# A change to a kernel

A Trainium2 kernel in Tile. Each change is traced through the code before it is run; then its result is given, and at the end why.

## The inputs

From the reference program:

~~~python
D_MODEL = 1024
BATCH = 1
SEQ = 512
DEPTH = 2
MLSTM_HEADS = 4
MLSTM_QK_DIM = 64
MLSTM_V_DIM = 128
MLSTM_QK_W = MLSTM_HEADS * MLSTM_QK_DIM
MLSTM_W = MLSTM_HEADS * MLSTM_V_DIM
MLSTM_CHUNK = 128
QK_CONV = 4
FORGET_BIAS = 3.0
ATTN_HEADS = 8
ATTN_KV_HEADS = 2
ATTN_HEAD_DIM = 64
ATTN_W = ATTN_HEADS * ATTN_HEAD_DIM
ATTN_KV_W = ATTN_KV_HEADS * ATTN_HEAD_DIM
WINDOW = 128
ROPE_THETA = 10000.0
MIX_W = MLSTM_W + ATTN_W
SPLITS = (MLSTM_QK_W, MLSTM_QK_W, MLSTM_W, MLSTM_W, 2 * MLSTM_HEADS, ATTN_W, ATTN_KV_W, ATTN_KV_W)
IN_W = sum(SPLITS)
D_FF = 2816
FFN_CONV = 3
EPS = 1e-6
kernel_name = "hymba_mlstm_swa_sink_convffn"
_drawn_inputs = setup_inputs
def setup_inputs(seed: int = 0) -> dict:
    key = jax.random.key(seed)
    ks = jax.random.split(key, 20)
    f32 = jnp.float32
    nrm = lambda k, shape: jax.random.normal(k, shape, f32)
    return {
        "x": nrm(ks[0], (BATCH, SEQ, D_MODEL)),
        "g_pre_mix": 1.0 + 0.05 * nrm(ks[1], (DEPTH, D_MODEL)),
        "w_in": nrm(ks[2], (DEPTH, D_MODEL, IN_W)) * D_MODEL ** -0.5,
        "qk_conv_w": nrm(ks[3], (DEPTH, QK_CONV, 2 * MLSTM_QK_W)) * QK_CONV ** -0.5,
        "qk_conv_b": 0.02 * nrm(ks[4], (DEPTH, 2 * MLSTM_QK_W)),
        "gate_bias": jnp.concatenate([0.1 * nrm(ks[5], (DEPTH, MLSTM_HEADS)),
                                      FORGET_BIAS + 0.5 * nrm(ks[6], (DEPTH, MLSTM_HEADS))], axis=-1),
        "mh_norm_g": 1.0 + 0.05 * nrm(ks[7], (DEPTH, MLSTM_W)),
        "attn_sinks": 0.5 * nrm(ks[8], (DEPTH, ATTN_HEADS)),
        "w_out": nrm(ks[9], (DEPTH, MIX_W, D_MODEL)) * MIX_W ** -0.5,
        "g_post_mix": 1.0 + 0.05 * nrm(ks[10], (DEPTH, D_MODEL)),
        "g_pre_ffn": 1.0 + 0.05 * nrm(ks[11], (DEPTH, D_MODEL)),
        "w_up": nrm(ks[12], (DEPTH, D_MODEL, 2 * D_FF)) * D_MODEL ** -0.5,
        "ffn_conv_w": nrm(ks[13], (DEPTH, FFN_CONV, 2 * D_FF)) * FFN_CONV ** -0.5,
        "w_down": nrm(ks[14], (DEPTH, D_FF, D_MODEL)) * D_FF ** -0.5,
        "g_post_ffn": 1.0 + 0.05 * nrm(ks[15], (DEPTH, D_MODEL)),
    }
def setup_inputs(seed=0):
    import zlib
    import numpy as np
    out = dict(_drawn_inputs(seed))
    spreads = {}
    factors = {'attn_sinks': 2.728}
    for name, (base, spread) in spreads.items():
        noise = np.random.default_rng([zlib.crc32(name.encode()), seed]).standard_normal(out[name].shape)
        drawn = base * np.exp(spread * noise) if base else spread * noise
        out[name] = __import__('jax').numpy.asarray(drawn.astype(out[name].dtype))
    for name, factor in factors.items():
        out[name] = (out[name] * factor).astype(out[name].dtype)
    return out
~~~

## The kernel

This version passes the check below.

~~~python
import math
from contextlib import ExitStack
import concourse.bass as bass
import concourse.tile as tile
from concourse import mybir
from concourse._compat import with_exitstack
F32 = mybir.dt.float32
F32R = mybir.dt.float32r
BF16 = mybir.dt.bfloat16
U16 = mybir.dt.uint16
AF = mybir.ActivationFunctionType
ALU = mybir.AluOpType
L = 2
D = 1024
S = 512
NT = 4
DFF = 2816
NK2 = 11
NTAIL = 5
GF = (8, 3, 4, 6)
START = 36
MF = (3, 2, 3, 3, 2)
EPS = 1e-6
NEG = -1e30
SLOT = 1024
WRK = 520
VAW = 2088
C_ID = 0
C_TRI = 128
C_SEL = 256
C_K = 272
C_SUP = 272
C_SLO = 400
C_MCAU = 528
C_N = 656
P_QK = 0
P_FF = 20
P_SINK = 152
P_GB = 160
P_N = 168
@with_exitstack
def tile_hymba_trunk(ctx: ExitStack, tc, x, wch, wta, wtb, wout, wup, wdn, par, gv, mhg, cst, rope, out):
    nc = tc.nc
    NOSYNC = mybir.DependencyInfo(mybir.DependencyClass.NoSync, mybir.DependencyReason.DATA)
    def after(ins, prev):
        if prev is not None:
            tc.add_manual_dep(ins.ins, prev.ins.name, NOSYNC, reason="slots")
        return ins
    keep = ctx.enter_context(tc.tile_pool(name="keep", bufs=1))
    vp = ctx.enter_context(tc.tile_pool(name="vp", bufs=1))
    gp = ctx.enter_context(tc.tile_pool(name="gp", bufs=21))
    hp = ctx.enter_context(tc.tile_pool(name="hp", bufs=8))
    wp = ctx.enter_context(tc.tile_pool(name="wp", bufs=6))
    rp = ctx.enter_context(tc.tile_pool(name="rp", bufs=3))
    wk = ctx.enter_context(tc.tile_pool(name="wk", bufs=10))
    gbp = ctx.enter_context(tc.tile_pool(name="gbp", bufs=2))
    sp = ctx.enter_context(tc.tile_pool(name="sp", bufs=2))
    pp = ctx.enter_context(tc.tile_pool(name="pp", bufs=4, space=bass.MemoryType.PSUM))
    cnt = [0]
    def nm(s):
        cnt[0] += 1
        return f"{s}_{cnt[0]}"
    def slot(dt=F32, pool=None):
        pool = pool or gp
        if pool is gp:
            t = gp.tile([128, SLOT], dt, tag="g", name=nm("g"))
        elif pool is hp:
            t = hp.tile([128, 1024], dt, tag="h", name=nm("h"))
        else:
            t = wp.tile([128, 1024], dt, tag="w", name=nm("w"))
        return t
    def work(dt=F32):
        return wk.tile([128, WRK], dt, tag="wk", name=nm("wk"))
    def psum():
        return pp.tile([128, 512], F32, tag="aux", name=nm("aux"))
    def acc():
        return pp.tile([128, 512], F32, tag="acc", name=nm("acc"))
    def small(n, tag):
        return sp.tile([128, n], F32, tag=tag, name=nm(tag), bufs=1 if n >= 16 else 4)
    def wsplit(src, n, pool, gate=None, gate2=None):
        raw = rp.tile([128, 1024], F32, tag="raw", name=nm("raw"))
        nc.sync.dma_start(raw[:, :n], src)
        hi = slot(F32R, pool)
        lo = slot(F32R, pool)
        i = nc.scalar.activation(hi[:, :n], raw[:, :n], AF.Copy)
        after(i, gate)
        after(nc.vector.tensor_tensor(lo[:, :n], raw[:, :n], hi[:, :n].bitcast(F32), ALU.subtract), gate2)
        return (hi, lo), i
    newest = [None]
    def mm3(o, ls, rs, first, last):
        i = None
        for n, (a, b) in enumerate(((0, 0), (0, 1), (1, 0))):
            i = nc.tensor.matmul(o, ls[a], rs[b], start=first and n == 0, stop=last and n == 2)
        newest[0] = i
        return i
    def split_evac(ps, hi, lo):
        i = nc.scalar.activation(hi, ps, AF.Copy)
        return i, nc.vector.tensor_tensor(lo, ps, hi.bitcast(F32), ALU.subtract)
    cs = keep.tile([128, C_K], F32, name="cs")
    ident = cs[:, C_ID:C_ID + 128]
    tri = cs[:, C_TRI:C_TRI + 128]
    ones = tri[:, 127:128].to_broadcast([128, 128])
    identb = keep.tile([128, 128], BF16, name="identb")
    sup = keep.tile([128, 128], BF16, name="sup")
    slo = keep.tile([128, 128], BF16, name="slo")
    caub = keep.tile([128, 128], BF16, name="caub")
    def masks(gate):
        cm = slot()
        after(nc.gpsimd.dma_start(cm[:, 0:C_N - C_K], cst[:, C_K:C_N]), gate)
        nc.vector.tensor_copy(identb, ident)
        nc.vector.tensor_copy(sup, cm[:, C_SUP - C_K:C_SUP - C_K + 128])
        nc.vector.tensor_copy(slo, cm[:, C_SLO - C_K:C_SLO - C_K + 128])
        nc.vector.tensor_copy(caub, cm[:, C_MCAU - C_K:C_MCAU - C_K + 128])
    negs = keep.tile([128, 1], F32, name="negs")
    nc.gpsimd.memset(negs, NEG)
    neghalf = keep.tile([128, 4], F32, name="neghalf")
    nc.gpsimd.memset(neghalf, -0.5)
    gpk = keep.tile([128, 64], F32, name="gpk")
    ta = keep.tile([128, 80], F32, name="ta")
    nM = keep.tile([128, 64], F32, name="nM")
    for t, o in ((ta, 16), (ta, 48), (nM, 0), (nM, 32)):
        nc.gpsimd.memset(t[:, o:o + 16], 1.0)
    hi16 = keep.tile([128, 32], F32R, name="hi16")
    Cst = keep.tile([128, 2, 132], F32, name="Cst")
    xs = [keep.tile([128, D], F32, name=f"x{c}") for c in range(NT)]
    def xload(c, eng=nc.sync):
        eng.dma_start(xs[c], x[c * 128:(c + 1) * 128, :])
    def gload(l, i, eng=None, gate=None):
        g = gbp.tile([128, D], F32, tag="gb", name=nm("gb"))
        after((eng or nc.gpsimd).dma_start(g, gv[l, i:i + 1, :].to_broadcast([128, D])), gate)
        return g
    sq, st, ev = {}, {}, {}
    def prenorm_a(c, gb, gate=None):
        junk = wk.tile([128, 1024], BF16, tag="wk", name=nm("junk"))
        ss = small(1, "ss")
        sq[c] = nc.scalar.activation(junk, xs[c], AF.Square, scale=1.0 / 32, accum_out=ss)
        after(sq[c], gate)
        rs = small(1, "rs")
        nc.gpsimd.tensor_scalar(rs, ss, EPS, None, ALU.add)
        nc.gpsimd.tensor_tensor(rs, rs, neghalf[:, 0:1], ALU.pow)
        hs = []
        for hf in range(2):
            h = work()
            sl = slice(hf * 512, hf * 512 + 512)
            st[c] = nc.vector.scalar_tensor_tensor(h[:, :512], xs[c][:, sl], rs, gb[:, sl], ALU.mult, ALU.mult)
            hs.append(h)
        return hs
    def prenorm_b(c, hs, hT):
        for hf in range(2):
            ps = psum()
            for k in range(4):
                nc.tensor.transpose(ps[:, k * 128:(k + 1) * 128], hs[hf][:, k * 128:(k + 1) * 128], ident)
            q = [ps[:, j * 256:(j + 1) * 256].rearrange("p (k t) -> p k t", k=2) for j in range(2)]
            o = [[hT[a][2 * hf + j][:, :1024].rearrange("p (k t) -> p k t", k=2)[:, :, c * 128:(c + 1) * 128]
                  for j in range(2)] for a in range(2)]
            for j in range(2):
                i = nc.scalar.activation(o[0][j], q[j], AF.Copy)
            for j in range(2):
                ev[c] = i, nc.vector.tensor_tensor(o[1][j], q[j], o[0][j].bitcast(F32), ALU.subtract)
    def postnorm(c, p0, p1, gb, done=None):
        junk = wk.tile([128, 1024], BF16, tag="wk", name=nm("junk"))
        ss = small(2, "ss2")
        ts = []
        for hf, p in ((0, p0), (1, p1)):
            sl = slice(hf * 512, hf * 512 + 512)
            nc.scalar.activation(junk[:, sl], p[:, :512], AF.Square, scale=1.0 / 32, accum_out=ss[:, hf:hf + 1])
            t = work()
            nc.vector.tensor_tensor(t[:, :512], p[:, :512], gb[:, sl], ALU.mult)
            ts.append(t)
        rs = small(1, "rs")
        nc.gpsimd.tensor_scalar(rs, ss[:, 0:1], ss[:, 1:2], EPS, ALU.add, ALU.add)
        nc.gpsimd.tensor_tensor(rs, rs, neghalf[:, 0:1], ALU.pow)
        for hf in range(2):
            sl = slice(hf * 512, hf * 512 + 512)
            nc.vector.scalar_tensor_tensor(xs[c][:, sl], ts[hf][:, :512], rs, xs[c][:, sl], ALU.mult, ALU.add)
            if done is not None:
                nc.sync.dma_start(done[:, sl], xs[c][:, sl])
    def new_hT(pool):
        return [[slot(F32R, pool) for _ in range(4)] for _ in range(2)]
    def hTk(hT, k, t0=0, t1=S):
        return [hT[a][k // 2][:, (k % 2) * 512 + t0:(k % 2) * 512 + t1] for a in range(2)]
    def layer_consts(l, gate):
        pt = keep.tile([128, P_N], F32, tag=f"par{l}", name=f"par{l}")
        after(nc.gpsimd.dma_start(pt, par[l]), gate)
        gh = keep.tile([128, 512], F32, tag="gh", name=f"gh{l}")
        after(nc.gpsimd.dma_start(gh, mhg[l:l + 1, :].to_broadcast([128, 512])), gate)
        ns = keep.tile([128, 8], F32, tag=f"ns{l}", name=f"ns{l}")
        nc.gpsimd.tensor_scalar(ns, pt[:, P_SINK:P_SINK + 8], -1.0, None, ALU.mult)
        return pt, gh, ns
    class Filler:
        def __init__(self, *gens):
            self.gens = list(gens)
        def run(self, n=10 ** 6):
            while n > 0 and self.gens:
                try:
                    next(self.gens[0])
                    n -= 1
                except StopIteration:
                    self.gens.pop(0)
    def head_weights(l, units, gate, gate2=None):
        return [wsplit(wta[l, u], 784, wp if u < 2 else gp, gate, gate2)[0] for u in units]
    class Layer:
        pass
    def start_layer(l, gate, uA=None):
        y = Layer()
        y.l = l
        y.uA = uA or head_weights(l, range(4), gate)
        y.pt, y.gh, y.nsink = layer_consts(l, gate)
        rc = slot()
        after(nc.gpsimd.dma_start(rc[:, :1024], rope), gate)
        y.rcos, y.rsin = rc[:, 0:512], rc[:, 512:1024]
        y.avt = slot()[:, :512].rearrange("p (c d) -> p c d", c=4)
        va = vp.tile([128, VAW], F32, tag="va", name=nm("va"))
        y.vaug = [va[:, c * 516:c * 516 + 516].rearrange("p (h e) -> p h e", h=4) for c in range(NT)]
        for c in range(NT):
            after(nc.gpsimd.memset(y.vaug[c][:, :, 128:129], 1.0), gate)
        y.hps = {}
        y.gt = small(32, "gt")[:, :].rearrange("p (g h c) -> p g h c", g=2, h=4)
        return y
    def head(y, hT, c, us=range(4)):
        if 0 in us:
            y.hps[c] = acc()
        ps = y.hps[c]
        for u in us:
            for kq in range(2):
                k = 2 * u + kq
                w = [y.uA[u][a][:, kq * 392:kq * 392 + 392] for a in range(2)]
                mm3(ps[:, :392], hTk(hT, k, c * 128, c * 128 + 128), w, k == 0, k == 7)
        if 3 in us:
            nc.scalar.activation(y.avt[:, c], ps[:, 0:128], AF.Copy)
            nc.scalar.activation(
                y.vaug[c][:, 0:2, 0:128], ps[:, 136:392].rearrange("p (h e) -> p h e", h=2), AF.Copy)
            nc.vector.tensor_tensor(
                y.gt[:, :, :, c], ps[:, 128:136].rearrange("p (g h) -> p g h", g=2),
                y.pt[:, P_GB:P_GB + 8].rearrange("p (g h) -> p g h", g=2), ALU.add)
    def hc(ap):
        return ap.rearrange("p (h c) -> p h c", h=4)
    def gates(y, fill):
        gi = y.gt[:, 0].rearrange("p h c -> p (h c)")
        gf = y.gt[:, 1].rearrange("p h c -> p (h c)")
        e1 = small(16, "e1")
        nc.vector.scalar_tensor_tensor(e1, gf, -1.0, gf, ALU.mult, ALU.min)
        nc.scalar.activation(e1, e1, AF.Exp)
        nc.scalar.activation(e1, e1, AF.Ln, bias=1.0)
        lf = small(16, "lf")
        nc.vector.scalar_tensor_tensor(lf, gf, 0.0, e1, ALU.min, ALU.subtract)
        fill.run(GF[0])
        pg = psum()
        nc.tensor.matmul(pg[:, 0:16], tri, lf, start=True, stop=True)
        nc.tensor.matmul(pg[:, 16:32], ones, lf, start=True, stop=True)
        bb = small(32, "bb")
        nc.vector.tensor_copy(bb, pg[:, 0:32])
        av = ta[:, 64:80]
        nc.vector.tensor_tensor(av, gi, bb[:, 0:16], ALU.subtract)
        def split16(t, o, v, hi):
            nc.vector.tensor_copy(hi, v)
            nc.vector.tensor_copy(t[:, o:o + 16], hi.bitcast(F32))
            nc.vector.tensor_tensor(t[:, o + 32:o + 48], v, hi.bitcast(F32), ALU.subtract)
        split16(ta, 0, av, hi16[:, 0:16])
        fill.run(GF[1])
        pa = psum()
        nc.tensor.transpose(pa[0:16, 128:256], av, ident)
        nc.tensor.transpose(pa[0:64, 0:128], ta[:, 0:64], ident)
        aT = work()
        nc.vector.tensor_copy(aT[0:16, 0:128], pa[0:16, 128:256])
        nc.vector.tensor_tensor_scan(aT[0:16, 128:256], aT[0:16, 0:128], aT[0:16, 0:128], NEG, ALU.max, ALU.max)
        y.eT = sp.tile([64, 128], F32R, tag="eT", name=nm("eT"), bufs=1)
        nc.vector.tensor_copy(y.eT, pa[0:64, 0:128])
        fill.run(GF[2])
        pm = psum()
        nc.tensor.transpose(pm[:, 0:16], aT[0:16, 128:256], ident[0:16, 0:16])
        nc.tensor.matmul(pm[:, 16:32], aT[0:16, 255:256].to_broadcast([16, 128]), ident[0:16, 0:16], start=True, stop=True)
        am = small(32, "am")
        nc.vector.tensor_copy(am, pm[:, 0:32])
        mb = small(20, "mb")[:, :].rearrange("p (h c) -> p h c", h=4)
        nc.vector.memset(mb[:, :, 0:1], 0.0)
        for h in range(4):
            nc.vector.tensor_tensor_scan(
                mb[:, h, 1:5], am[:, 16 + 4 * h:20 + 4 * h], bb[:, 16 + 4 * h:20 + 4 * h], 0.0, ALU.max, ALU.add)
        m0 = mb[:, :, 0:4]
        ml = small(16, "ml")
        nc.vector.tensor_tensor(hc(ml), hc(am[:, 16:32]), m0, ALU.max)
        mt = small(16, "mt")
        nc.vector.tensor_tensor(hc(mt), hc(am[:, 0:16]), m0, ALU.max)
        nmt = small(16, "nmt")
        nc.vector.tensor_scalar(nmt, mt, -1.0, None, ALU.mult)
        split16(nM, 16, nmt, hi16[:, 16:32])
        nc.vector.tensor_tensor(hc(gpk[:, 0:16]), m0, hc(mt), ALU.subtract)
        nc.vector.tensor_tensor(gpk[:, 16:32], av, ml, ALU.subtract)
        nc.vector.tensor_tensor(hc(gpk[:, 32:48]), m0, hc(ml), ALU.subtract)
        nc.vector.scalar_tensor_tensor(gpk[:, 48:64], bb[:, 0:16], -1.0, mt, ALU.mult, ALU.subtract)
        gx = small(64, "gx")
        nc.scalar.activation(gx, gpk, AF.Exp)
        y.winter, y.wst, dec, y.flo = (hc(gx[:, 16 * i:16 * i + 16]) for i in range(4))
        y.decp = small(8, "decp")[:, :].rearrange("p (j c) -> p j c", j=2)
        for p in range(2):
            nc.vector.tensor_copy(
                y.decp[64 * p:64 * p + 64],
                dec[64 * p:64 * p + 64].rearrange("p (j q) c -> p j q c", q=2)[:, :, p, :])
        fill.run(GF[3])
        pn = psum()
        nc.tensor.transpose(pn[0:64, 0:128], nM, ident)
        y.nT = sp.tile([64, 128], F32, tag="nT", name=nm("nT"), bufs=1)
        nc.vector.tensor_copy(y.nT, pn[0:64, 0:128])
    def zchan(y, hT, j, done, mid=None):
        w = wsplit(wch[y.l, j], 1024, wp)[0]
        ps = acc()
        for k in range(8):
            mm3(ps, [w[a][:, k * 128:(k + 1) * 128] for a in range(2)], hTk(hT, k), k == 0, k == 7)
            if mid is not None and k == 4:
                mid()
            yield
        return done(ps)
    def rotary(y, ps, outs):
        r0 = work()
        nc.scalar.activation(r0[:, :512], ps, AF.Copy)
        r1 = work()
        for b in range(4):
            s = (b ^ 1) * 32
            nc.scalar.dma_start(r1[b * 32:b * 32 + 32, :512], r0[s:s + 32, :512])
        o = work()
        nc.vector.tensor_tensor(o[:, :512], ps, y.rcos, ALU.mult)
        def finish():
            nc.vector.tensor_tensor(r1[:, :512], r1[:, :512], y.rsin, ALU.mult)
            outs(o, r1)
        return finish
    def zchans(y, hT):
        y.qh = [slot(F32R) for _ in range(2)]
        y.ql = [slot(F32R) for _ in range(2)]
        k2 = slot()
        kk = [k2[:, 512 * p:512 * p + 512] for p in range(2)]
        y.kh, y.kl = slot(F32R), slot(F32R)
        def kdone(ps):
            def outs(o, r1):
                for p in range(2):
                    r, q = slice(64 * p, 64 * p + 64), slice(64 - 64 * p, 128 - 64 * p)
                    nc.vector.tensor_tensor(kk[p][r, :512], o[r, :512], r1[r, :512], ALU.add)
                    nc.gpsimd.dma_start(kk[p][q, :512], kk[p][r, :512])
            return rotary(y, ps, outs)
        def ksplit():
            for p in range(2):
                split_evac(kk[p][:, :512], y.kh[:, p * 512:p * 512 + 512], y.kl[:, p * 512:p * 512 + 512])
        def qdone(j):
            def outs(o, r1):
                nc.vector.tensor_tensor(r1[:, :512], o[:, :512], r1[:, :512], ALU.add)
                cs = slice((j % 2) * 512, (j % 2) * 512 + 512)
                split_evac(r1[:, :512], y.qh[j // 2][:, cs], y.ql[j // 2][:, cs])
            return lambda ps: rotary(y, ps, outs)
        y.qk = [slot() for _ in range(2)]
        def cdone(j):
            def done(ps):
                u = work()
                cw = y.pt[:, P_QK + 5 * j:P_QK + 5 * j + 5]
                nc.scalar.activation(u[:, :512], ps, AF.Identity, bias=cw[:, 4:5], scale=cw[:, 3:4])
                for d in range(1, 4):
                    nc.vector.scalar_tensor_tensor(
                        u[:, d:512], ps[:, 0:512 - d], cw[:, 3 - d:4 - d], u[:, d:512], ALU.mult, ALU.add)
                th = work()
                nc.scalar.activation(th[:, :512], u[:, :512], AF.Tanh, scale=0.5)
                nc.vector.scalar_tensor_tensor(
                    y.qk[j // 2][:, (j % 2) * 512:(j % 2) * 512 + 512], th[:, :512], 1.0, u[:, :512], ALU.add, ALU.mult)
            return done
        nxt = None
        for j, done in ((4, kdone), (1, qdone(1)), (0, qdone(0)), (5, cdone(0)), (2, qdone(2)), (3, qdone(3)),
                        (6, cdone(1)), (7, cdone(2)), (8, cdone(3))):
            nxt = yield from zchan(y, hT, j, done, nxt)
            if j == 0:
                ksplit()
    def ztok(y, hT, gidx):
        if gidx == 0:
            y.sg = [slot() for _ in range(2)]
        banks = [acc() for _ in range(NT)]
        for u in range(4):
            w = wsplit(wtb[y.l, gidx * 4 + u], 768, wp)[0]
            for c in range(NT):
                for kq in range(2):
                    k = 2 * u + kq
                    mm3(banks[c][:, :384], hTk(hT, k, c * 128, c * 128 + 128),
                        [w[a][:, kq * 384:kq * 384 + 384] for a in range(2)], k == 0, k == 7)
                    yield
        for c in range(NT):
            s = y.sg[c // 2][:, (c % 2) * 512:(c % 2) * 512 + 512]
            if gidx == 0:
                nc.scalar.activation(
                    y.vaug[c][:, 2:4, 0:128], banks[c][:, 0:256].rearrange("p (h e) -> p h e", h=2), AF.Copy)
                nc.scalar.activation(s[:, 0:128], banks[c][:, 256:384], AF.Tanh, scale=0.5)
            else:
                nc.scalar.activation(s[:, 128:512], banks[c][:, 0:384], AF.Tanh, scale=0.5)
                nc.vector.scalar_tensor_tensor(s, s, 1.0, y.gh, ALU.add, ALU.mult)
    class Att:
        pass
    def wide(t, n):
        return t.rearrange("p (o k) -> p o k", o=1).to_broadcast([128, n, 128])
    def att1(y, b, kv):
        t = Att()
        t.b, t.kv = b, kv
        k0 = 128 if b == 0 else 0
        mx = small(4, "mx")
        pss = [psum()[:, :].rearrange("p (g k) -> p g k", g=2) for _ in range(2)]
        k1 = (b + 1) * 128
        ks = slice(kv * 512 + (b - 1) * 128 + k0, kv * 512 + k1)
        for pr in range(2):
            qs = slice(pr * 512 + b * 128, pr * 512 + b * 128 + 128)
            for n, (q, k) in enumerate(((y.qh, y.kh), (y.qh, y.kl), (y.ql, y.kh))):
                for p in range(2):
                    r = slice(64 * p, 64 * p + 64)
                    i = nc.tensor.matmul(pss[p][:, pr, k0:256], q[kv][r, qs], k[r, ks], start=n == 0, stop=n == 2)
                    if n == 0:
                        after(i, newest[0])
        for p in range(2):
            o = pss[p][:, :, 128:256]
            old = pss[p][:, :, 0:128] if b else negs.rearrange("p (o k) -> p o k", o=1).to_broadcast([128, 2, 128])
            nc.vector.copy_predicated(o, wide(sup.bitcast(U16), 2), old)
            nc.vector.tensor_reduce(mx[:, 2 * p:2 * p + 2], o, mybir.AxisListType.X, ALU.max)
        ns = y.nsink[:, 4 * kv:4 * kv + 4]
        nmx = small(4, "nmx")
        nc.vector.scalar_tensor_tensor(nmx, mx, -0.125, ns, ALU.mult, ALU.min)
        t.P = P = work()[:, :512].rearrange("p (g k) -> p g k", g=4)
        den = small(8, "den")
        for g in range(4):
            nc.scalar.activation(
                P[:, g], pss[g // 2][:, g % 2, 128:256], AF.Exp,
                bias=nmx[:, g:g + 1], scale=0.125, accum_out=den[:, g:g + 1])
        es = small(4, "es")
        nc.vector.tensor_tensor(es, nmx, ns, ALU.subtract)
        nc.scalar.activation(den[:, 4:8], es, AF.Exp)
        rd = small(4, "rd")
        nc.vector.tensor_tensor(rd, den[:, 0:4], den[:, 4:8], ALU.add)
        nc.vector.reciprocal(rd, rd)
        nc.vector.tensor_tensor(P, P, rd[:, :].rearrange("p (h o) -> p h o", o=1).to_broadcast([128, 4, 128]), ALU.mult)
        return t
    def att2(y, t):
        ps = psum()
        for g in range(4):
            nc.tensor.transpose(ps[:, g * 128:(g + 1) * 128], t.P[:, g], ident)
        t.PT = slot()
        for kh in ((1, 0) if t.b else (1,)):
            nc.vector.tensor_tensor(
                t.PT[:, kh * 512:kh * 512 + 512].rearrange("p (g k) -> p g k", g=4),
                ps[:, :].rearrange("p (g k) -> p g k", g=4), wide(tri if kh else slo, 4), ALU.mult)
    def att3(y, t, aos):
        k = t.kv, t.b // 2
        if t.b % 2 == 0:
            aos[k] = psum()
        o = (t.b % 2) * 256
        for p in range(2):
            for kh in ((1, 0) if t.b else (1,)):
                y.lastpv = nc.tensor.matmul(
                    aos[k][64 * p:64 * p + 64, o:o + 256], y.avt[:, t.b - 1 + kh, t.kv * 64:t.kv * 64 + 64],
                    t.PT[:, kh * 512 + p * 256:kh * 512 + p * 256 + 256], start=kh == 1, stop=kh == 0 or t.b == 0,
                    skip_group_check=True)
    def att4(y, b, kv, po):
        for i in (b - 1, b):
            if kv == 0:
                y.mix[i][1] = slot(F32R)
            m = y.mix[i][1]
            o = (i % 2) * 256
            split_evac(po[:, o:o + 256], m[:, kv * 256:kv * 256 + 256], m[:, 512 + kv * 256:512 + kv * 256 + 256])
    def hd(t, h, c):
        p = h % 2
        return t[64 * p:64 * p + 64, (h // 2) * 512 + c * 128:(h // 2) * 512 + c * 128 + 128]
    def ml1(y, c):
        R = work(F32R)
        nc.vector.tensor_tensor(
            R[0:64, :512].rearrange("p (h t) -> p h t", h=4),
            y.nT.rearrange("p (o t) -> p o t", o=1).to_broadcast([64, 4, 128]),
            cs[0:64, C_SEL + 4 * c:C_SEL + 4 * c + 4].rearrange("p (h o) -> p h o", o=1).to_broadcast([64, 4, 128]),
            ALU.mult)
        pe = psum()
        nc.tensor.matmul(
            pe[:, :].rearrange("p (h t) -> p h t", h=4), identb,
            caub[:, :].rearrange("p (o t) -> p o t", o=1).to_broadcast([128, 4, 128]),
            start=True, stop=False, skip_group_check=True)
        nc.tensor.matmul(pe, y.eT, R[0:64, :512], start=False, stop=True, skip_group_check=True)
        E = work()
        nc.scalar.activation(E[:, :512], pe, AF.Exp)
        pS = [psum()[:, 0:256].rearrange("p (j t) -> p j t", j=2) for _ in range(2)]
        for j in range(2):
            for p in range(2):
                nc.tensor.matmul(pS[p][:, j], hd(y.qk[1], 2 * j + p, c), hd(y.qk[0], 2 * j + p, c), start=True, stop=True)
        Ev = E[:, :512].rearrange("p (q j t) -> p q j t", q=2, j=2)
        for p in range(2):
            nc.vector.scalar_tensor_tensor(Ev[:, p], pS[p], 0.03125, Ev[:, p], ALU.mult, ALU.mult)
        return Ev
    def ml2(y, c, Ev):
        num = work()[:, :516].rearrange("p (q j e) -> p q j e", q=2, j=2)
        if c:
            pi = [psum()[:, 0:258].rearrange("p (j e) -> p j e", j=2) for _ in range(2)]
            for j in range(2):
                for p in range(2):
                    nc.tensor.matmul(pi[p][:, j], hd(y.qk[0], 2 * j + p, c), Cst[64 * p:64 * p + 64, j, 0:129],
                                     start=True, stop=True)
            for p in range(2):
                for j in range(2):
                    nc.scalar.activation(num[:, p, j], pi[p][:, j], AF.Copy, scale=y.winter[:, 2 * j + p, c:c + 1])
        for p in range(2):
            pi = psum()[:, 0:258].rearrange("p (j e) -> p j e", j=2)
            for j in range(2):
                nc.tensor.matmul(pi[:, j], Ev[:, p, j], y.vaug[c][:, 2 * j + p], start=True, stop=True)
            if c:
                nc.vector.tensor_tensor(num[:, p], num[:, p], pi, ALU.add)
            else:
                nc.vector.tensor_copy(num[:, p], pi)
        rd = small(4, "rdm")
        rdv = rd[:, :].rearrange("p (q j) -> p q j", q=2)
        den = num[:, :, :, 128]
        fl = y.flo.rearrange("p (j q) c -> p q j c", q=2)[:, :, :, c]
        nc.vector.scalar_tensor_tensor(rdv, den, -1.0, fl, ALU.mult, ALU.max)
        nc.vector.tensor_tensor(rdv, rdv, den, ALU.max)
        nc.vector.reciprocal(rd, rd)
        ss = small(4, "ssm")
        junk = wk.tile([128, 1024], BF16, tag="wk", name=nm("junk"))
        for o in range(4):
            nc.scalar.activation(junk[:, o * 128:o * 128 + 128], num[:, o // 2, o % 2, 0:128], AF.Square,
                                 scale=rd[:, o:o + 1], accum_out=ss[:, o:o + 1])
        nc.vector.tensor_scalar(ss, ss, 1.0 / 128, EPS, ALU.mult, ALU.add)
        nc.gpsimd.tensor_tensor(ss, ss, neghalf, ALU.pow)
        nc.vector.scalar_tensor_tensor(rd, rd, 0.5, ss, ALU.mult, ALU.mult)
        return num, rd
    def ml3a(y, c):
        pk = psum()
        for j in range(2):
            nc.tensor.transpose(pk[:, j * 128:(j + 1) * 128], y.qk[1][:, j * 512 + c * 128:j * 512 + c * 128 + 128], ident)
        kw = work()[:, :256].rearrange("p (h d) -> p h d", h=4)
        nc.vector.scalar_tensor_tensor(
            kw, pk[:, 0:256].rearrange("p (h d) -> p h d", h=4), 0.03125,
            y.wst[:, :, c:c + 1].to_broadcast([128, 4, 64]), ALU.mult, ALU.mult)
        return kw
    def ml3b(y, c, kw):
        pc = psum()[:, 0:258].rearrange("p (j e) -> p j e", j=2)
        for h in range(4):
            p = h % 2
            nc.tensor.matmul(pc[64 * p:64 * p + 64, h // 2], kw[:, h], y.vaug[c][:, h], start=True, stop=True,
                             skip_group_check=True)
        for j in range(2):
            if c:
                nc.vector.scalar_tensor_tensor(
                    Cst[:, j, 0:129], Cst[:, j, 0:129], y.decp[:, j, c:c + 1], pc[:, j], ALU.mult, ALU.add)
            else:
                nc.vector.tensor_copy(Cst[:, j, 0:129], pc[:, j])
    def ml4(y, c, num, rd):
        mo = work()
        s = y.sg[c // 2][:, (c % 2) * 512:(c % 2) * 512 + 512]
        for h in range(4):
            o = (h % 2) * 2 + h // 2
            nc.vector.scalar_tensor_tensor(
                mo[:, h * 128:h * 128 + 128], num[:, h % 2, h // 2, 0:128], rd[:, o:o + 1], s[:, h * 128:h * 128 + 128],
                ALU.mult, ALU.mult)
        return mo
    def ml5(y, c, mo):
        ps = psum()
        for h in range(4):
            nc.tensor.transpose(ps[:, h * 128:(h + 1) * 128], mo[:, h * 128:(h + 1) * 128], ident)
        m = slot(F32R)
        y.mix[c][0] = m
        split_evac(ps, m[:, 0:512], m[:, 512:1024])
    def outproj(y, c, step, ps=None):
        if step == 0:
            ps = [acc() for _ in range(2)]
        for k in ((4, 5, 6, 7), (0, 1, 2, 3))[step]:
            m = [y.mix[c][k // 4][:, a * 512 + (k % 4) * 128:a * 512 + (k % 4) * 128 + 128] for a in range(2)]
            for hf in range(2):
                mm3(ps[hf], m, [y.wo[k][a][:, hf * 512:hf * 512 + 512] for a in range(2)], k == 4, k == 3)
        return ps
    def conv3(y, ps, j):
        u = work()
        cw = y.pt[:, P_FF + 3 * j:P_FF + 3 * j + 3]
        nc.scalar.activation(u[:, :512], ps, AF.Copy, scale=cw[:, 2:3])
        for d in range(1, 3):
            nc.vector.scalar_tensor_tensor(
                u[:, d:512], ps[:, 0:512 - d], cw[:, 2 - d:3 - d], u[:, d:512], ALU.mult, ALU.add)
        return u
    hT = new_hT(hp)
    hs = {}
    xload(0)
    gb = gload(0, 0, nc.scalar)
    nc.sync.dma_start(cs, cst[:, 0:C_K])
    hs[0] = prenorm_a(0, gb)
    uA = head_weights(0, (0,), sq[0], st[0])
    prenorm_b(0, hs[0], hT)
    uA += head_weights(0, (1,), ev[0][0], ev[0][1])
    xload(1)
    hs[1] = prenorm_a(1, gb, ev[0][0])
    prenorm_b(1, hs[1], hT)
    uA += head_weights(0, (2,), ev[1][0], ev[1][1])
    xload(2)
    uA += head_weights(0, (3,), ev[1][0], ev[1][1])
    xload(3)
    hs[2] = prenorm_a(2, gb)
    hs[3] = prenorm_a(3, gb)
    y = start_layer(0, sq[3], uA)
    head(y, hT, 0, (0, 1))
    head(y, hT, 1, (0, 1))
    head(y, hT, 0, (2,))
    head(y, hT, 1, (2,))
    prenorm_b(2, hs[2], hT)
    head(y, hT, 2, (0, 1, 2))
    for c in range(3):
        head(y, hT, c, (3,))
    prenorm_b(3, hs[3], hT)
    head(y, hT, 3)
    masks(sq[3])
    for l in range(L):
        y.mix = [[None, None] for _ in range(NT)]
        fill = Filler(zchans(y, hT), ztok(y, hT, 0))
        gates(y, fill)
        its = [(b, kv) for kv in range(2) for b in range(NT)]
        ts = {}
        aos = {}
        fill.run(START - sum(GF))
        for i in range(len(its) + 3):
            if i < len(its):
                ts[i] = att1(y, *its[i])
            fill.run(3)
            if 0 <= i - 1 < len(its):
                att2(y, ts[i - 1])
            fill.run(3)
            if 0 <= i - 2 < len(its):
                att3(y, ts[i - 2], aos)
            fill.run(3)
            if 0 <= i - 3 < len(its) and its[i - 3][0] % 2:
                b, kv = its[i - 3]
                att4(y, b, kv, aos[kv, b // 2])
        fill.run()
        fill = Filler(ztok(y, hT, 1))
        Ev, kw, nr = {}, {}, {}
        Ev[0] = ml1(y, 0)
        gpost = gload(l, 1, nc.sync, y.lastpv)
        gpre = gload(l, 2, nc.sync, y.lastpv)
        fill.run(MF[0])
        for c in range(NT):
            if c < NT - 1:
                kw[c] = ml3a(y, c)
                fill.run(MF[1])
                Ev[c + 1] = ml1(y, c + 1)
                fill.run(MF[2])
                nr[c] = ml2(y, c, Ev[c])
                ml3b(y, c, kw[c])
                fill.run(MF[3])
            else:
                fill.run(MF[4])
                nr[c] = ml2(y, c, Ev[c])
        fill.run()
        y.wo = [None] * 8
        for k in (4, 5, 6, 7, 0, 1, 2, 3):
            y.wo[k], _ = wsplit(wout[l, k], 1024, hp if k < 4 else gp if k < 7 else wp, y.lastpv if 4 <= k < 7 else None)
        hT2 = new_hT(gp)
        mo, ops = {}, {}
        def norms(c, p0, p1):
            postnorm(c, p0, p1, gpost)
            hs[c] = prenorm_a(c, gpre)
        for c in range(2):
            mo[c] = ml4(y, c, *nr[c])
        ops[0] = outproj(y, 0, 0)
        ops[1] = outproj(y, 1, 0)
        ml5(y, 0, mo[0])
        outproj(y, 0, 1, ops[0])
        ml5(y, 1, mo[1])
        mo[2] = ml4(y, 2, *nr[2])
        norms(0, *ops[0])
        for c in range(1, NT):
            outproj(y, c, 1, ops[c])
            if c + 1 < NT:
                ml5(y, c + 1, mo[c + 1])
                ops[c + 1] = outproj(y, c + 1, 0)
            if c + 2 < NT:
                mo[c + 2] = ml4(y, c + 2, *nr[c + 2])
            norms(c, *ops[c])
            if c < NT - 1:
                prenorm_b(c - 1, hs[c - 1], hT2)
        G = [[None] * NK2 for _ in range(2)]
        first = {}
        def upw(j):
            return wsplit(wup[l, j], 1024, wp)[0]
        seq = [j for i in range(2 * NK2) for j in (i, i + 2 * NK2)]
        for n0 in range(0, 3):
            j = seq[n0]
            w = upw(j)
            first[j] = (acc(), w)
        for hf in range(2):
            for n0 in range(0, 3):
                ps, w = first[seq[n0]]
                for k in range(8):
                    mm3(ps[:, hf * 256:hf * 256 + 256], [w[a][:, k * 128:(k + 1) * 128] for a in range(2)],
                        hTk(hT2, k, hf * 256, hf * 256 + 256), k == 0, k == 7)
                if hf == 0 and n0 < 2:
                    prenorm_b(2 + n0, hs[2 + n0], hT2)
        for i in range(2 * NK2):
            us = []
            for j in (i, i + 2 * NK2):
                if j in first:
                    ps = first[j][0]
                else:
                    w = upw(j)
                    ps = acc()
                    for k in range(8):
                        mm3(ps, [w[a][:, k * 128:(k + 1) * 128] for a in range(2)], hTk(hT2, k), k == 0, k == 7)
                us.append(conv3(y, ps, j))
            s = work()
            nc.scalar.activation(s[:, :512], us[0][:, :512], AF.Silu)
            nc.vector.tensor_tensor(s[:, :512], s[:, :512], us[1][:, :512], ALU.mult)
            k2 = i // 2
            if i % 2 == 0:
                for a in range(2):
                    G[a][k2] = slot(F32R, hp if k2 < 4 else gp)
            o = [G[a][k2][:, (i % 2) * 512:(i % 2) * 512 + 512] for a in range(2)]
            _, lastg = split_evac(s[:, :512], o[0], o[1])
        gpost = gload(l, 3)
        gpre = gload(l + 1, 0) if l + 1 < L else None
        banks = [[acc() for _ in range(NT)], None]
        def down(hf, k2, w, c):
            for kq in range(2):
                k = 2 * k2 + kq
                mm3(banks[hf][c], [G[a][k2][:, kq * 512 + c * 128:kq * 512 + c * 128 + 128] for a in range(2)],
                    [w[a][:, kq * 512:kq * 512 + 512] for a in range(2)], k == 0, k == 2 * NK2 - 1)
        for hf in range(2):
            if hf:
                banks[1] = [psum() for _ in range(NT)]
            for k2 in range(NK2 - (NTAIL if hf else 0)):
                w, _ = wsplit(wdn[l, hf, k2], 1024, wp)
                for c in range(NT):
                    down(hf, k2, w, c)
        tail = []
        for k2 in range(NK2 - NTAIL, NK2):
            w, gate = wsplit(wdn[l, 1, k2], 1024, gp, lastg)
            tail.append(w)
        more = l + 1 < L
        if more:
            hT = new_hT(hp)
            y = start_layer(l + 1, gate)
        for c in range(NT):
            for n, k2 in enumerate(range(NK2 - NTAIL, NK2)):
                down(1, k2, tail[n], c)
            if more and c >= 2:
                prenorm_b(c - 2, hs[c - 2], hT)
            postnorm(c, banks[0][c], banks[1][c], gpost, None if more else out[c * 128:(c + 1) * 128, :])
            if more:
                hs[c] = prenorm_a(c, gpre)
        if more:
            for c in range(NT):
                head(y, hT, c)
                if c + 2 < NT:
                    prenorm_b(c + 2, hs[c + 2], hT)
def _consts():
    import numpy as np
    c = np.zeros((128, C_N), np.float32)
    i = np.arange(128)
    c[:, C_ID:C_ID + 128] = np.eye(128)
    c[:, C_TRI:C_TRI + 128] = i[:, None] <= i[None, :]
    c[:, C_SUP:C_SUP + 128] = i[:, None] < i[None, :]
    c[:, C_SLO:C_SLO + 128] = i[:, None] > i[None, :]
    c[:, C_MCAU:C_MCAU + 128] = np.where(i[:, None] <= i[None, :], 0.0, NEG)
    for cc in range(4):
        for h in range(4):
            o = C_SEL + 4 * cc + (h % 2) * 2 + h // 2
            for r in range(4):
                c[16 * r + h * 4 + cc, o] = 1.0
    f32 = np.float32
    inv = (f32(1.0) / np.power(f32(10000.0), np.arange(0, 64, 2, dtype=np.float32) / f32(64))).astype(np.float32)
    ang = (np.arange(512, dtype=np.float32)[:, None] * inv[None, :]).astype(np.float32)
    cos, sin = np.cos(ang).astype(np.float32).T, np.sin(ang).astype(np.float32).T
    r = np.concatenate([np.concatenate([cos, cos, cos, cos], 0), np.concatenate([-sin, sin, -sin, sin], 0)], 1)
    return c, np.ascontiguousarray(r, dtype=np.float32)
def _arrays(inputs):
    import numpy as np
    a = {k: np.asarray(v) for k, v in inputs.items()}
    w = a["w_in"].reshape(L, 8, 128, 2312)
    mq, mk, mv, mo, mif, aq, ak, av = np.split(w, [256, 512, 1024, 1536, 1544, 2056, 2184], axis=3)
    ch = np.concatenate([aq, ak, mq, mk], 3).reshape(L, 8, 128, 9, 128)
    wch = ch.transpose(0, 3, 2, 1, 4).reshape(L, 9, 128, 1024)
    ga = np.concatenate([av, mif, mv[..., :256]], 3).reshape(L, 4, 2, 128, 392)
    wta = ga.transpose(0, 1, 3, 2, 4).reshape(L, 4, 128, 784)
    gbs = []
    for g in (np.concatenate([mv[..., 256:], mo[..., :128]], 3), mo[..., 128:]):
        gbs.append(g.reshape(L, 4, 2, 128, 384).transpose(0, 1, 3, 2, 4).reshape(L, 4, 128, 768))
    wtb = np.concatenate(gbs, 1)
    wout = a["w_out"].reshape(L, 8, 128, 1024)
    wup = a["w_up"].reshape(L, 8, 128, 44, 128).transpose(0, 3, 2, 1, 4).reshape(L, 44, 128, 1024)
    wdn = a["w_down"].reshape(L, 11, 2, 128, 2, 512).transpose(0, 4, 1, 3, 2, 5).reshape(L, 2, 11, 128, 1024)
    qw = a["qk_conv_w"].reshape(L, 4, 4, 128).transpose(0, 3, 2, 1)
    qb = a["qk_conv_b"].reshape(L, 4, 128).transpose(0, 2, 1)[..., None]
    qp = np.concatenate([qw, qb], 3).reshape(L, 128, 20)
    fw = a["ffn_conv_w"].reshape(L, 3, 44, 128).transpose(0, 3, 2, 1).reshape(L, 128, 132)
    sk = np.broadcast_to(a["attn_sinks"][:, None, [0, 2, 1, 3, 4, 6, 5, 7]], (L, 128, 8))
    gb = np.broadcast_to(a["gate_bias"][:, None, :], (L, 128, 8))
    par = np.concatenate([qp, fw, sk, gb], 2)
    gv = np.stack([a["g_pre_mix"], a["g_post_mix"], a["g_pre_ffn"], a["g_post_ffn"]], 1)
    cst, rope = _consts()
    out = dict(x=a["x"].reshape(512, 1024), wch=wch, wta=wta, wtb=wtb, wout=wout, wup=wup, wdn=wdn, par=par, gv=gv,
               mhg=a["mh_norm_g"], cst=cst, rope=rope)
    return {k: np.ascontiguousarray(v) for k, v in out.items()}
def kernel(**inputs):
    import concourse.bacc as _bacc
    import concourse.tile as _tile
    from concourse import mybir as _mybir
    from concourse.bass_utils import run_bass_kernel_spmd as _run
    nc = _bacc.Bacc("TRN2", target_bir_lowering=False, num_devices=1, dynamic_dma_scratch_size=8192)
    arrays, args = {}, []
    for name, a in _arrays(inputs).items():
        arrays[f"in_{name}_dram"] = a
        args.append(nc.dram_tensor(f"in_{name}_dram", a.shape, _mybir.dt.from_np(a.dtype), kind="ExternalInput").ap())
    args.append(nc.dram_tensor("out_0_dram", (512, 1024), _mybir.dt.float32, kind="ExternalOutput").ap())
    with _tile.TileContext(nc) as tc:
        tile_hymba_trunk(tc, *args)
    r = _run(nc, [arrays], core_ids=[0])
    return r.results[0]["out_0_dram"].reshape(1, 512, 1024)
~~~

## The check

Each version is built for the chip and then run in the instruction-level simulator with its race detector on. The run must end, and the outputs must be finite and agree with the reference within bounds. A version can fail by a data race, a semaphore race, a deadlock, NaN or inf, wrong values, a read of memory that it has not written, or a refusal by the build. The simulator fills memory that was never written with NaN and refuses most reads of bytes that still belong to an earlier tile. Tile gives a tile its slot at its first write; tiles of one tag take their slots in the order in which the code first writes them, while other ready work may be reordered; a deadlock over slots is found when the kernel is built.

## Change 1, to the kernel above

~~~diff
--- before.py
+++ after.py
@@ -16,7 +16,7 @@
 NT = 4
 DFF = 2816
 NK2 = 11
-NTAIL = 5
+NTAIL = 4
 GF = (8, 3, 4, 6)
 START = 36
 MF = (3, 2, 3, 3, 2)
@@ -55,6 +55,7 @@
     wk = ctx.enter_context(tc.tile_pool(name="wk", bufs=10))
     gbp = ctx.enter_context(tc.tile_pool(name="gbp", bufs=2))
     sp = ctx.enter_context(tc.tile_pool(name="sp", bufs=2))
+    dp = ctx.enter_context(tc.tile_pool(name="dp", bufs=1, space=bass.MemoryType.DRAM))
     pp = ctx.enter_context(tc.tile_pool(name="pp", bufs=4, space=bass.MemoryType.PSUM))
     cnt = [0]
     def nm(s):
@@ -570,6 +571,31 @@
             nc.vector.scalar_tensor_tensor(
                 u[:, d:512], ps[:, 0:512 - d], cw[:, 2 - d:3 - d], u[:, d:512], ALU.mult, ALU.add)
         return u
+    def forms(G, D7, k2, e, o):
+        for a in range(2):
+            G[a][k2] = slot(F32R, hp if k2 < 4 else gp)
+        g0, g1 = G[0][k2], G[1][k2]
+        a11, a21, a12, a22 = e[:, 0:256], e[:, 256:512], o[:, 0:256], o[:, 256:512]
+        t, u = work(), work()
+        nc.vector.tensor_tensor(t[:, 0:256], a21, a22, ALU.subtract)
+        nc.vector.tensor_tensor(t[:, 256:512], t[:, 0:256], a11, ALU.subtract)
+        nc.vector.tensor_tensor(u[:, 0:256], a12, t[:, 256:512], ALU.add)
+        nc.vector.tensor_tensor(u[:, 256:512], a11, a21, ALU.subtract)
+        split_evac(a11, g0[:, 0:256], g1[:, 0:256])
+        split_evac(a22, g0[:, 256:512], g1[:, 256:512])
+        _, last = split_evac(t[:, 0:512], g0[:, 512:1024], g1[:, 512:1024])
+        uh, ul, y = work(F32R), work(F32R), work(F32R)
+        split_evac(u[:, 0:512], uh[:, 0:512], ul[:, 0:512])
+        split_evac(a12, y[:, 0:256], y[:, 256:512])
+        D7[0][k2] = dp.tile([128, 1024], F32R, tag=f"dx{k2}", name=nm("dx"))
+        if k2 % 2 == 0:
+            D7[1][k2] = dp.tile([128, 1024], F32R, tag=f"dy{k2}", name=nm("dy"))
+        else:
+            D7[1][k2] = D7[1][k2 - 1]
+        nc.gpsimd.dma_start(D7[0][k2][:, 0:512], uh[:, 0:512])
+        nc.gpsimd.dma_start(D7[0][k2][:, 512:1024], ul[:, 0:512])
+        nc.gpsimd.dma_start(D7[1][k2][:, (k2 % 2) * 512:(k2 % 2) * 512 + 512], y[:, 0:512])
+        return last
     hT = new_hT(hp)
     hs = {}
     xload(0)
@@ -669,6 +695,7 @@
             if c < NT - 1:
                 prenorm_b(c - 1, hs[c - 1], hT2)
         G = [[None] * NK2 for _ in range(2)]
+        D7 = [[None] * NK2, [None] * NK2]
         first = {}
         def upw(j):
             return wsplit(wup[l, j], 1024, wp)[0]
@@ -699,41 +726,111 @@
             s = work()
             nc.scalar.activation(s[:, :512], us[0][:, :512], AF.Silu)
             nc.vector.tensor_tensor(s[:, :512], s[:, :512], us[1][:, :512], ALU.mult)
-            k2 = i // 2
             if i % 2 == 0:
-                for a in range(2):
-                    G[a][k2] = slot(F32R, hp if k2 < 4 else gp)
-            o = [G[a][k2][:, (i % 2) * 512:(i % 2) * 512 + 512] for a in range(2)]
-            _, lastg = split_evac(s[:, :512], o[0], o[1])
+                ge = s
+            else:
+                lastg = forms(G, D7, i // 2, ge, s)
         gpost = gload(l, 3)
         gpre = gload(l + 1, 0) if l + 1 < L else None
-        banks = [[acc() for _ in range(NT)], None]
-        def down(hf, k2, w, c):
-            for kq in range(2):
-                k = 2 * k2 + kq
-                mm3(banks[hf][c], [G[a][k2][:, kq * 512 + c * 128:kq * 512 + c * 128 + 128] for a in range(2)],
-                    [w[a][:, kq * 512:kq * 512 + 512] for a in range(2)], k == 0, k == 2 * NK2 - 1)
-        for hf in range(2):
-            if hf:
-                banks[1] = [psum() for _ in range(NT)]
-            for k2 in range(NK2 - (NTAIL if hf else 0)):
-                w, _ = wsplit(wdn[l, hf, k2], 1024, wp)
-                for c in range(NT):
-                    down(hf, k2, w, c)
+        def raw(src, n=1024):
+            t = rp.tile([128, 1024], F32, tag="raw", name=nm("raw"))
+            nc.sync.dma_start(t[:, :n], src)
+            return t
+        def parts(src, pool):
+            w = slot(F32R, pool)
+            split_evac(src, w[:, 0:512], w[:, 512:1024])
+            return [w[:, a * 512:a * 512 + 512] for a in range(2)]
+        def add(p, q):
+            t = work()
+            nc.vector.tensor_tensor(t[:, :512], p, q, ALU.add)
+            return t[:, :512]
+        def left(n, k2, t):
+            if n in FA:
+                o = FA[n] * 256 + t * 128
+                return [G[a][k2][:, o:o + 128] for a in range(2)]
+            if n == 2:
+                o = (k2 % 2) * 512 + t * 128
+                return [Y[k2][:, o + a * 256:o + a * 256 + 128] for a in range(2)]
+            o = t * 128 + (256 if n == 7 else 0)
+            return [X[k2][:, o + a * 512:o + a * 512 + 128] for a in range(2)]
+        def prod(n, k2, t, w):
+            mm3(B[n][t], left(n, k2, t), w, k2 == 0, k2 == NK2 - 1)
+        FA = {1: 0, 4: 1, 5: 2, 6: 3}
+        X, Y, B = {}, {}, {}
+        for n in (1, 6, 5, 4):
+            B[n] = [psum() if n in (1, 6) else acc() for _ in range(2)]
+        ends = []
+        for k2 in range(NK2):
+            pool = wp if k2 < NK2 - 2 else gp
+            ra, rb = raw(wdn[l, 2 * k2]), raw(wdn[l, 2 * k2 + 1])
+            w = {1: parts(ra[:, 0:512], pool)}
+            t1 = add(ra[:, 0:512], ra[:, 512:1024])
+            w[5] = parts(t1, pool)
+            t2 = add(t1, rb[:, 512:1024])
+            w[6] = parts(t2, pool)
+            t4 = add(t2, rb[:, 0:512])
+            w[4] = parts(t4, pool)
+            if k2 < NK2 - 2:
+                for n in (1, 5, 6, 4):
+                    for t in range(2):
+                        prod(n, k2, t, w[n])
+            else:
+                ends.append((k2, w))
+        s1, sE, sF = slot(), slot(), slot()
+        for n in (1, 6, 5, 4):
+            for t in range(2):
+                for k2, w in ends:
+                    prod(n, k2, t, w[n])
+        us = []
+        for t in range(2):
+            nc.scalar.activation(s1[:, t * 512:t * 512 + 512], B[1][t], AF.Copy)
+        for t in range(2):
+            us.append(add(s1[:, t * 512:t * 512 + 512], B[6][t]))
+        for t in range(2):
+            nc.vector.tensor_tensor(sE[:, t * 512:t * 512 + 512], B[5][t], us[t], ALU.subtract)
+        for t in range(2):
+            nc.vector.tensor_tensor(sF[:, t * 512:t * 512 + 512], us[t], B[4][t], ALU.add)
+        B = {n: [psum() if n < 7 else acc() for _ in range(2)] for n in (2, 3, 7)}
         tail = []
-        for k2 in range(NK2 - NTAIL, NK2):
-            w, gate = wsplit(wdn[l, 1, k2], 1024, gp, lastg)
-            tail.append(w)
+        for k2 in range(NK2):
+            pool = wp if k2 < NK2 - NTAIL else gp
+            X[k2] = slot(F32R)
+            nc.gpsimd.dma_start(X[k2], D7[0][k2])
+            if k2 % 2 == 0:
+                Y[k2] = slot(F32R)
+                nc.gpsimd.dma_start(Y[k2], D7[1][k2])
+            else:
+                Y[k2] = Y[k2 - 1]
+            rb, ra = raw(wdn[l, 2 * k2 + 1]), raw(wdn[l, 2 * k2][:, 512:1024], 512)
+            w = {2: parts(rb[:, 0:512], pool), 3: parts(rb[:, 512:1024], pool)}
+            w[7] = parts(add(ra[:, 0:512], rb[:, 512:1024]), pool)
+            if k2 < NK2 - NTAIL:
+                for n in (2, 3, 7):
+                    for t in range(2):
+                        prod(n, k2, t, w[n])
+            else:
+                tail.append((k2, w))
         more = l + 1 < L
         if more:
             hT = new_hT(hp)
-            y = start_layer(l + 1, gate)
+            y = start_layer(l + 1, None)
+        def comb(p, q, op):
+            t = work()
+            nc.vector.tensor_tensor(t[:, :512], p, q, op)
+            return t
         for c in range(NT):
-            for n, k2 in enumerate(range(NK2 - NTAIL, NK2)):
-                down(1, k2, tail[n], c)
+            t = c % 2
+            for n in ((2, 3) if c < 2 else (7,)):
+                for k2, w in tail:
+                    prod(n, k2, t, w[n])
             if more and c >= 2:
                 prenorm_b(c - 2, hs[c - 2], hT)
-            postnorm(c, banks[0][c], banks[1][c], gpost, None if more else out[c * 128:(c + 1) * 128, :])
+            sl = slice(t * 512, t * 512 + 512)
+            if c < 2:
+                p = comb(s1[:, sl], B[2][t], ALU.add), comb(sE[:, sl], B[3][t], ALU.add)
+            else:
+                p = comb(sF[:, sl], B[7][t], ALU.add), comb(sE[:, sl], B[7][t], ALU.subtract)
+            postnorm(c, *p, gpost, None if more else out[c * 128:(c + 1) * 128, :])
             if more:
                 hs[c] = prenorm_a(c, gpre)
         if more:
@@ -776,7 +873,7 @@
     wtb = np.concatenate(gbs, 1)
     wout = a["w_out"].reshape(L, 8, 128, 1024)
     wup = a["w_up"].reshape(L, 8, 128, 44, 128).transpose(0, 3, 2, 1, 4).reshape(L, 44, 128, 1024)
-    wdn = a["w_down"].reshape(L, 11, 2, 128, 2, 512).transpose(0, 4, 1, 3, 2, 5).reshape(L, 2, 11, 128, 1024)
+    wdn = a["w_down"].reshape(L, 22, 128, 1024)
     qw = a["qk_conv_w"].reshape(L, 4, 4, 128).transpose(0, 3, 2, 1)
     qb = a["qk_conv_b"].reshape(L, 4, 128).transpose(0, 2, 1)[..., None]
     qp = np.concatenate([qw, qb], 3).reshape(L, 128, 20)
~~~

### Trace

1. The diff, hunk by hunk.
- `NTAIL` 5 to 4: the held down-projection steps are now k2 = 7..10.
- New DRAM pool `dp`, `bufs=1`.
- New `forms`: allocates `G[a][k2]` (tag "h" for k2 < 4, else "g"), five "wk" tiles, and DRAM tiles `dx{k2}`, `dy{k2}`, each [128, 1024] F32R; three `nc.gpsimd` DMAs.
- `D7` list per layer.
- FFN loop: the even `s` is kept as `ge`, and `forms` runs on odd i.
- Down projection replaced by seven products in two passes: tags "raw", "w", "g", "wk", PSUM "aux" and "acc"; new `s1`, `sE`, `sF`, `X`, `Y`; `start_layer` loses its gate.
- `wdn` becomes (L, 22, 128, 1024).

2. Algebra. Output block C = A·B, where a11/a21 are tokens 0-255/256-511 of the even hidden chunk and a12/a22 those of the odd chunk. `ra` = [b11|b12], `rb` = [b21|b22].
- P1 = a11·b11, P2 = a12·b21, P3 = (a12+a21−a22−a11)·b22, P4 = a22·(b11+b12+b22+b21).
- P5 = (a21−a22)(b11+b12), P6 = (a21−a22−a11)(b11+b12+b22), P7 = (a11−a21)(b12+b22).
- C11 = P1+P2, as `comb(s1, B[2])` forms it.
- `us` = P1+P6 = (a21−a22)(b11+b12+b22) − a11(b12+b22).
- `sE` = P5−us = −(a21−a22)b22 + a11b12 + a11b22. Adding P3 gives a11b12 + a12b22 = C12.
- `sE`−P7 = a22b22 + a21b12 = C22.
- `sF` = us+P4 = a21(b11+b12+b22) + a22b21 − a11(b12+b22). Adding P7 gives a21b11 + a22b21 = C21.
The identities hold.

3. Offsets in `left`. `FA = {1: 0, 4: 1, 5: 2, 6: 3}` matches g0 columns 0, 256, 512, 768, which hold a11, a22, `t[:, 0:256]`, `t[:, 256:512]`. `X` holds uh at 0:512 and ul at 512:1024, read at `o + a * 512`, with +256 for n = 7. `Y` holds hi at 0:256 and lo at 256:512 of each half, read at `o + a * 256`. All agree with the writers.

4. PSUM. Pass one takes two "aux" each for n = 1, 6 and two "acc" each for n = 5, 4: four of four per tag. Each tile is one bank with one group, started at `k2 == 0`. The held k2 = 9, 10 follow in order, with stop at 10. Pass two takes four "aux" and two "acc" after `s1`, `us`, `sE`, `sF` have read the old ones. Does `prenorm_b(c - 2, ...)` at c = 2 find an "aux"? `comb` at c = 0 has read `B[2][0]` and `B[3][0]`, which frees two. Each new `tensor_tensor` has at most one PSUM input.

5. Slots of tag "g" (21), pass one. `G` for k2 = 4..10 holds 14. `hT2` (8) is freed after the last up matmul at i = 21. In pass one 14 + 8 held weights (k2 = 9, 10) make 22. Is that a cycle? `G[.][4..8]` are released by the products of k2 ≤ 8, which depend only on "w" weights, so the 22nd write waits and then proceeds.

6. Tag "g", pass two, layer 0. `s1`, `sE`, `sF`: 3. Held: `X[7..10]` 4; `Y[6]` (used by k2 = 7), `Y[8]`, `Y[10]` 3; weights 4 × 3 = 12. The sum is 22 against 21, which needs a closer look. The write order is X7, w7(2,3,7), X8, Y8, w8, X9, w9, X10, Y10, w10(2), w10(3), w10(7). The 22nd is `w[7]` of k2 = 10. It is first needed at c = 2. The n = 2 weights and `Y` are released after `prod(2, ·, 1)` at c = 1, which needs only earlier tiles. On data alone no cycle exists. `start_layer` then writes `rc` and four `uA` tiles in "g", none read before `head`. The risk is the order within tag "g": the waiting `split_evac` must not sit ahead of "g" writes that c = 0, 1 products need. Those products are TensorE instructions whose weights were all written earlier and whose banks are already open, so they run without the stalled engines. The slot frees, and this suspicion closes on `for n in ((2, 3) if c < 2 else (7,))`.

7. Tag "wk" (10) in `forms`: `ge`, `s`, `t`, `u`, `uh`, `ul`, `y` make at most 7 live, and the `conv3` outputs are already consumed. In pass one `t1`, `t2`, `t4` are short-lived. This fits. Tag "raw" (3) holds two per k2.

8. Who writes the DRAM tiles before they are read? `dx{k2}` gets both halves: `[:, 0:512]` from uh and `[:, 512:1024]` from ul. `dy` is shared by pairs:
- k2 = 0 allocates `dy0` and writes 0:512; k2 = 1 takes `D7[1][0]` and writes 512:1024.
- k2 = 4, 5 fill `dy4` likewise, and k2 = 8, 9 fill `dy8`.
- k2 = 10 is the last trip, as `NK2 = 11`. It is even, allocates `dy10` and writes `[:, (10 % 2) * 512 : 512]` = 0:512. No k2 = 11 follows.
Columns 512:1024 of `dy10`, 2048 bytes per row on 128 rows, have no writer.

9. The read. In pass two, `if k2 % 2 == 0: ... nc.gpsimd.dma_start(Y[k2], D7[1][k2])` copies the whole [128, 1024] tile. At k2 = 10 in layer 0 the source includes the unwritten half. Tag `dy10` has had no earlier tile, so those bytes hold the NaN fill. Do they reach a product? `left(2, 10, t)` reads `o = 0 + t * 128` and `o + 256`, columns 0:512 only, so the NaN half of `Y[10]` is never consumed and the output is not touched. The access itself remains a read of never-written DRAM on every schedule.

10. Layer 1 repeats it under a new name. `dp.tile(..., tag="dy10", name=nm("dy"))` makes a new tile. The new tile again writes 0:512 only, and the full-width DMA reads 512:1024, bytes that this tile never wrote. The check names such a read as a failure.

11. Remaining places. Both sides of each DMA to or from a `dp` tile are F32R and these DMAs are issued from GpSimd. The Trainium skill, "DMA: Bandwidth & Descriptors", says a float32r destination always counts as a cast and casts belong to the GpSimd path, so the engine is legal. The same page says one queue does not order a DMA write before a DMA read; here both name the same pool tile, and Tile's dependency supplies the wait. `postnorm` now reads SBUF `comb` tiles at `[:, :512]`, fully written. SBUF pools do not grow. The local `y` in `forms` does not rebind the layer's `y`. Precision: the sums widen operand magnitude by a small factor while the hi/lo split stays.

12. Weighing. The algebra, offsets and banks hold. The "g" count of 22 in steps 5 and 6 resolves through releases, though a scheduling deadlock at build stays possible after the gate on `start_layer` was dropped. The fault certain on every schedule is the full-width read of half-written `dy10`. If the simulator lets the NaN copy through in layer 0, the same read comes again in layer 1. The forecast is a read of unwritten memory at `nc.gpsimd.dma_start(Y[k2], D7[1][k2])` for k2 = 10.

Verdict before the run: it reads memory that it has not written, or goes out of bounds (chance of passing: 14 in 100).

### Result

The version produced NaN or inf.

~~~text
NonfiniteError: dy_762_4136 has 65536 nan elements, 50%
~~~

## Trying a fix

Steps 8 and 9 found it: `dy10` is half written and read whole. The message's `dy_762_4136` names a "dy" tile, and its 65536 nan elements, 50%, are 128 rows times the 512 unwritten columns. The tile and its read must end at 512.

~~~diff
--- before.py
+++ after.py
@@ -590,5 +590,6 @@
         D7[0][k2] = dp.tile([128, 1024], F32R, tag=f"dx{k2}", name=nm("dx"))
         if k2 % 2 == 0:
-            D7[1][k2] = dp.tile([128, 1024], F32R, tag=f"dy{k2}", name=nm("dy"))
+            yw = 1024 if k2 + 1 < NK2 else 512
+            D7[1][k2] = dp.tile([128, yw], F32R, tag=f"dy{k2}", name=nm("dy"))
         else:
             D7[1][k2] = D7[1][k2 - 1]
@@ -799,5 +800,6 @@
             if k2 % 2 == 0:
                 Y[k2] = slot(F32R)
-                nc.gpsimd.dma_start(Y[k2], D7[1][k2])
+                yw = 1024 if k2 + 1 < NK2 else 512
+                nc.gpsimd.dma_start(Y[k2][:, :yw], D7[1][k2][:, :yw])
             else:
                 Y[k2] = Y[k2 - 1]
~~~

`dy10` now has 512 columns, all written by `forms`, and the copy moves just those. `left(2, 10, t)` reads no column of `Y[10]` past 511, so the unwritten SBUF half stays unread. The other five "dy" tiles keep both halves. Slot counts do not change, and the failing version already built. What remains is a race or a value error that the NaN stop hid; the algebra in step 2 speaks against the latter. Chance of passing: 85 in 100.

The patched version passed the check.

The run confirms that the half-written `dy10` and its full-width read were the fault, and that the race or value error feared in the forecast did not show; the patched version was not run on a chip. The patch cures the fault: it drops only the copy of 512 columns that no product reads, and keeps all seven products. The narrower tile and the narrower read were tested only together. No other staging tile lacks a writer.

## Why change 1 failed

The rule comes from the check: never-written memory holds NaN, and the simulator stopped on it although no product uses the copied half. Before the change the 22 trips of the FFN loop filled both halves of every `G` tile, and nothing was staged in DRAM; the change stages, in the "dy" tiles, one half tile per pair of those trips, which makes 11 halves, an odd count.

By the code only the checker objects: `left(2, 10, t)` reads columns 0:256 and 256:512 of `Y[10]`, so the copied half reaches no matmul. A chip run: not run.

The trace in hindsight. Steps 8 and 9 decided it. The result settles step 12's doubt: the simulator did not let the NaN copy through. It reported NaN, where the verdict had named a read of unwritten memory; the place and the cause were the ones forecast. Step 10's read in layer 1 was likely not reached, and the same repair removes it.

Step 6 is right in "writes `rc` and four `uA` tiles": only units 2 and 3 use `gp`, four tiles by hi and lo, written before `rc`; `y.avt` takes a sixth slot later, at its first write in `head`. The counts 20, 22 and 22 hold. The patched version keeps those "g" allocations and the dropped gate and passed, so the slot deadlock of step 12 does not arise at build.

To carry over. Every element that a DMA reads must have been written first. When several loop trips fill one staging tile, as the pairs do here, and the trip count is not a multiple of their number, run the last trip by hand and compare the columns written with the width of each DMA that reads the tile, even where no compute uses the surplus.
